# A change to a kernel

A Trainium2 kernel in raw Bass. Each change is traced through the code before it is run; then its result is given, and at the end why.

## The inputs

From the reference program:

~~~python
D_MODEL = 1024
BATCH = 1
SEQ = 512
DEPTH = 2
MIX_WIDTH = D_MODEL
A_HEADS = 4
A_HEAD_DIM = MIX_WIDTH // 2 // A_HEADS
A_WIDTH = A_HEADS * A_HEAD_DIM
B_HEADS = 4
B_HEAD_DIM = MIX_WIDTH // 2 // B_HEADS
B_WIDTH = B_HEADS * B_HEAD_DIM
IN_AB = A_WIDTH + 2 * B_WIDTH
CONV_WIDTH = 31
POOL_WINDOWS = (2, 4, 8, 16)
C_GROUPS = len(POOL_WINDOWS)
C_GROUP_DIM = D_MODEL // C_GROUPS
D_FF = int(math.ceil((8 * D_MODEL / 3) / 256) * 256)
N_EVEN = (DEPTH + 1) // 2
N_ODD = DEPTH // 2
RMS_EPS = 1e-6
LN_EPS = 1e-5
GRID_W = 64
CTX_LEN = 256
N_MIXERS = 2
BLOCK = 128
WINDOW = 128
HEAD_DIM = 64
A_HEADS_2 = D_MODEL // HEAD_DIM
A_KV_HEADS = max(1, A_HEADS_2 // 8)
B_HEADS_2 = D_MODEL // (2 * HEAD_DIM)
D_FF_2 = 4 * D_MODEL
N_MOD = 6
ROPE_BASE = 10000.0
SUBLN_EPS = 1e-5
NEG_INF = -1e30
DEEPNORM_ALPHA = (2 * DEPTH) ** 0.25
DEEPNORM_BETA = (8 * DEPTH) ** -0.25
N_A_LAYERS = (DEPTH + 1) // 2
N_B_LAYERS = DEPTH // 2
_drawn_inputs = setup_inputs
def setup_inputs(seed=0):
    out = dict(first_inputs(seed))
    for name, value in second_inputs(seed + 1).items():
        if name != "x":
            out[name + "_2"] = value
    return out
def setup_inputs(seed=0):
    import zlib
    import numpy as np
    out = dict(_drawn_inputs(seed))
    spreads = {}
    factors = {'conv_b': 3.7,
     'conv_ln_b': 7.282,
     'ctx_2': 3.409,
     'b_ada_2': 3.13,
     'a_wq_2': 5.403,
     'a_wk_2': 5.316,
     'a_sink_2': 8.0,
     'b_lq1_2': 64.0,
     'b_lk1_2': 64.0,
     'b_lq2_2': 8.0,
     'b_lk2_2': 64.0,
     'b_subln_g_2': 8.0}
    for name, (base, spread) in spreads.items():
        noise = np.random.default_rng([zlib.crc32(name.encode()), seed]).standard_normal(out[name].shape)
        drawn = base * np.exp(spread * noise) if base else spread * noise
        out[name] = __import__('jax').numpy.asarray(drawn.astype(out[name].dtype))
    for name, factor in factors.items():
        out[name] = (out[name] * factor).astype(out[name].dtype)
    return out
~~~

## The kernel

This version passes the check below. Parts that the changes do not touch are left out, as marked.

~~~python
import math
from contextlib import ExitStack
import numpy as np
import concourse.bass as bass
import concourse.mybir as mybir
F32 = mybir.dt.float32
F32R = mybir.dt.float32r
BF16 = mybir.dt.bfloat16
ALU = mybir.AluOpType
ACT = mybir.ActivationFunctionType
AX_X = mybir.AxisListType.X
P = 128
D = 1024
KT = D // P
T = 512
C = 256
TT = T + C
BLK = 2048
HALF = BLK // 2
# ... lines 20 to 22 left out
DH = 64
# ... lines 24 to 29 left out
D_FF = 2816
FF_IT = D_FF // 256
D_FF2 = 4096
ML_IT = D_FF2 // 256
# ... lines 34 to 39 stand in the diff
LAM_INIT = 0.8 - 0.6 * math.exp(-0.3)
SCALE = DH ** -0.5
NEG = -1e30
SUB_SCALE = 2.0 ** -40
# ... lines 44 to 48 left out
LEAD = 3
# ... lines 50 to 52 left out
X_ONLY = [(0, T)]
X_CTX = [(0, T), (T, C)]
PASSES = {"l1": [(0, 1)], "l2": [(0,), (1,)], "l3": [(0,)], "n5": [(0, 1)]}
B_WIN = 0
B_WOUT = B_WIN + 6
FF_BLOCKS = 5 * FF_IT + 2
B_FF = [B_WOUT + 4, B_WOUT + 4 + FF_BLOCKS + 1]
B_POOL = B_FF[0] + FF_BLOCKS
# ... lines 61 to 69 left out
B_ML = [B_ML0, B_ML1]
def is_ada(b):
    for first in B_FF:
        at = b - first
# ... lines 74 to 80 left out
SPLITS = [0]
# ... lines 82 to 84 left out
ADA_GROUP = 32
# ... lines 86 to 96 left out
def build(nc, ins, out):
    ctx = ExitStack()
    with ctx:
# ... lines 100 to 102 left out
        def share(signal, phases):
            before = 0
            for phase, n in phases.items():
                shared[f"{phase}_{signal}"] = (signal, before)
                before += n
        with_ctx = ["l1", "l2"]
        norms = ["n1", "n2", "n3", "n4", "n5", "l1", "l2", "l3", "l4"]
        tiles = {n: KT for n in norms}
        share("sq", tiles)
# ... lines 112 to 118 stand in the diff
        share("mu", {n: 1 for n in norms[5:]})
        share("d", {"l1": 2 * KT, "l2": 2 * KT, "l3": KT, "l4": KT})
# ... lines 121 to 127 stand in the diff
                shared[f"{phase}_up"] = (f"{kind}_up", (2 if kind == "ff" else 1) * steps * n)
                shared[f"{phase}_down"] = (f"{kind}_down", (KT - 2) * steps * n)
                shared[f"{phase}_dfree"] = (f"{kind}_dfree", (KT * steps + 8) * n)
        for n in range(2):
            shared[f"ff{n}_ada"] = ("ada", ADA_PAIRS * n)
            shared[f"ff{n}_sel"] = ("ada_sel", ADA_PAIRS * n)
            shared[f"ff{n}_arow"] = ("ada_row", 2 * ADA_PAIRS * n)
        sems = {}
        def sem(name):
            name = shared.get(name, (name, 0))[0]
            if name not in sems:
                sems[name] = ctx.enter_context(nc.semaphore(name))
# ... lines 140 to 145 stand in the diff
        Ahi = sb("Ahi", [P, KT, TT], F32R)
        Ahi_at = nc.sbuf_base - 4 * KT * TT
        Alo = sb("Alo", [P, KT, TT], F32R)
        whi = sb("whi", [P, RING, BLK], F32R)
        raw = sb("raw", [P, RING, BLK])
        wlo = nc.alloc_sbuf_tensor_at("wlo", [P, RING, BLK], F32R, offset=nc.sbuf_base - 4 * RING * BLK)
        tmp = sb("tmp", [P, 4, TT])
        std = sb("std", [P, TT])
        std_r = nc.alloc_sbuf_tensor_at("std_r", [P, TT], F32R, offset=nc.sbuf_base - 4 * TT)
        rstd = sb("rstd", [P, TT])
# ... lines 156 to 158 left out
        ones = sb("ones", [P, P])
        epsr = sb("epsr", [P, 3])
        modT = sb("modT", [P, 2, N_MOD * KT, 2])
# ... lines 162 to 170 left out
        ARENA = 16128
# ... lines 172 to 185 left out
        csil, _ = carve(ARENA - KT * ADA_GROUP, KT, ADA_GROUP)
        halves, HALVES_END = carve(H_END, 2, TT)
        dft, at = carve(0, 2, QT, T)
        upad, at = carve(at, 4, UP)
        conv, at = carve(at, 4, T)
        pf, at = carve(at, 4, T)
        zz, at = carve(at, 2, QT * 256)
        csd, at = carve(at, 256)
        fmap, at = carve(at, 4 * P)
        csm, at = carve(at, 4, 256)
        assert at <= ARENA - KT * ADA_GROUP
        hp, at = carve(0, KT, HPAD)
        pa, at = carve(at, 2, HPAD)
        pb, at = carve(at, 2, HPAD)
        assert at <= H_END
        icnt, at = carve(HALVES_END, 4, T)
        arow, at = carve(at, 2, 256)
        assert at <= ARENA - KT * ADA_GROUP
        O, O_END = carve(0, KT, TT)
        cosq, at = carve(HALVES_END, T)
        sinq, at = carve(at, T)
# ... lines 207 to 211 left out
        ptA0, at = carve(O_END, 5, T)
        vcur, at = carve(at, NTT, DH)
        assert at <= H_END
        kd, at = carve(base, 2, TT)
        vA, at = carve(at, NTT, P)
# ... lines 217 to 226 left out
        aT, at = carve(O_END, NTT, T)
        assert at <= H_END
        vB, at = carve(H_END, NTT, 256)
        assert at == HALVES_END
        q0 = nc.alloc_sbuf_tensor_at("q0", [P, KT, TT], F32R, offset=arena_at)
        at = base - 2 * P
# ... lines 233 to 237 left out
        ps = ctx.enter_context(nc.psum_tensor("ps", [P, 8, 512], F32))
# ... lines 239 to 245 left out
        def v(name, i, n=1):
            a = _cols[name][0] + i
            return vec[:, a:a + n]
# ... lines 249 to 283 left out
        def _(pool):
            def split(s, half, loaded, nth):
                part = slice(half * HALF, (half + 1) * HALF)
# ... lines 287 to 307 left out
            def split_swiglu(f):
                B0 = B_FF[f]
# ... lines 310 to 324 left out
            pool.wait_ge(*when("w_split", SPLITS[B_POOL + 1]))
            for k in range(6):
                pool.wait_ge(*when("pool_hi", k + 1))
                pool.tensor_tensor(Alo[:, k, 0:T], tmp[:, k % 4, 0:T], Ahi[:, k, 0:T], ALU.subtract).then_inc(sem("pool_lo"), 1)
            split_swiglu(1)
            split_run(B_KV, ring_end(B_WOA))
            with pool.Fori(0, 2) as g:
                for u in range(N_UNITS):
# ... lines 333 to 336 left out
                    pool.tensor_scalar(prob, prob, sm[:, u % 8, 2:3], 1.0, ALU.mult, ALU.mult).then_inc(sem("pA"), 1)
            def norm_residual(name, use, cols):
                width = sum(n for _, n in cols)
                pool.wait_ge(*when(f"{name}_m", len(cols) * KT))
                for i in range(KT + 1):
                    if i < KT:
                        pool.tensor_tensor(X[:, i, 0:width], X[:, i, 0:width], rstd[:, 0:width], ALU.mult).then_inc(sem(f"{name}_y"), 1)
                    if i >= 1:
                        pool.wait_ge(*when(f"{name}_y", i))
                        pool.tensor_scalar(X[:, i - 1, 0:width], X[:, i - 1, 0:width], rg[:, use, i - 1:i], rb[:, use, i - 1:i], ALU.mult,
                                           ALU.add).then_inc(sem(f"{name}_res"), 1)
# ... lines 348 to 352 left out
            norm_residual("l3", 3, X_ONLY)
            split_run(ring_end(B_ML1 + 2), N_BLOCKS)
        @block.tensor
        def _(pe):
            def product(dst, cols, b, off, rhs, k, kn):
                mm = None
                for w, part in ((whi, 0), (whi, 1), (wlo, 0)):
                    for c, (c0, n) in enumerate(cols):
                        mm = pe.matmul(dst[c], w[:, b % RING, off:off + P], rhs(k, part, c0, n),
                                       start=(k == 0 and w is whi and part == 0), stop=(k == kn - 1 and w is wlo))
                return mm
            def a_rhs(k, part, c0, n):
# ... lines 365 to 371 stand in the diff
                    for n, (ws, at) in enumerate(blocks):
                        if k % 4 == 0:
                            pe.wait_ge(*when("w_split", ws + (k // 4 + 1)))
                        for j in range(2):
                            mm = product(dsts[2 * n + j], cols, at, k * 256 + j * P, a_rhs, k, KT)
                            if j == 0 and k == KT - 1:
# ... lines 378 to 385 stand in the diff
                    for c, (c0, n) in enumerate(cols):
                        mm = pe.matmul(ps[:, bank + c, 0:n], ones[:, :], src(k)[:, c0:c0 + n],
                                       start=(k == 0), stop=(k == KT - 1))
                    mm.then_inc(sem(name), 1)
            def squares(k):
                return tmp[:, k % 4, :]
            def rms(name, bank=0):
                column_sums(f"{name}_sum", bank, X_ONLY, squares, f"{name}_sq")
            def layernorm(name, cols, x_ready, x_before, bank=0):
                for k in range(KT):
                    pe.wait_ge(*when(x_ready, x_before + k + 1))
                    for c, (c0, n) in enumerate(cols):
                        mm = pe.matmul(ps[:, bank + c, 0:n], ones[:, :], X[:, k, c0:c0 + n],
                                       start=(k == 0), stop=(k == KT - 1))
                mm.then_inc(sem(f"{name}_mu"), 1)
# ... lines 401 to 407 stand in the diff
                for i in ((0, 2, 3) if ready else range(4)):
# ... lines 409 to 415 stand in the diff
            win = [(SPLITS[B_WIN + i], B_WIN + i) for i in range(6)]
            banks = [[ps[:, j, :]] for j in range(8)]
            columns("win_done", win[0:2], X_ONLY, banks[0:4], "n1_out")
            columns("win_done", win[2:3], X_ONLY, banks[4:6])
            columns("win_done", win[3:4], X_ONLY, banks[6:8])
            pe.wait_ge(*when("u", 2))
            columns("win_done", win[4:5], X_ONLY, banks[0:2])
            columns("win_done", win[5:6], X_ONLY, banks[2:4])
# ... lines 424 to 449 left out
            for h in range(4):
                pe.wait_ge(*when("conv", h + 1))
                pe.matmul(ps[:, 4 + h, :], ones[:, :], conv[:, h, :], start=True, stop=True).then_inc(sem("cmu"), 1)
            for h in range(4):
                pe.wait_ge(*when("csq", h + 1))
                if h == 0:
# ... lines 456 to 475 stand in the diff
                if m % 4 == 0:
                    pe.wait_ge(*when("w_split", ws + (m // 4 + 1)))
                pe.wait_ge(*when(f"{name}_dfree", 8 * i + (m + 9 - slots)))
                dst = [ps[:, 4 + len(cols) * (m % slots) + c, 0:n] for c, (_, n) in enumerate(cols)]
# ... lines 480 to 491 stand in the diff
                def down(i, at, slot, more):
# ... lines 493 to 502 stand in the diff
                    down(i, at + 4, s, more)
                with pe.Fori(0, FF_IT // 3) as p:
                    for s in range(3):
                        step(3 * p + s, B0 + 4 + 5 * s, s, FF_SPLITS * p, 5 * p)
                for i in range(FF_IT // 3 * 3, FF_IT - 1):
                    step(i, B0 + 4 + 5 * i, i % 3)
                i = FF_IT - 1
                b = B0 + 4 + 5 * i
                pe.wait_ge(*when(f"{name}_ada", i + 1))
                for e in range(2):
# ... lines 513 to 522 stand in the diff
                    pe.wait_ge(*when("w_split", SPLITS[B_POOL] + g // 2 + 1))
                pe.wait_ge(*(when("pool_lo", 2 * g + 2) if g < 3 else when("pool_last", 2)))
                for m in range(2):
                    j = 2 * g + m
                    for k in range(2):
# ... lines 528 to 535 stand in the diff
            for k in range(KT):
                mm = product([ps[:, 0, :], ps[:, 1, 0:C]], X_CTX, B_KV + 1, k * 256, a_rhs, k, KT)
            mm.then_inc(sem("w_used"), 2)
            pe.wait_ge(*when("kvA_evac", 3))
# ... lines 540 to 543 left out
            dense("qA", B_WQA, X_CTX, None)
            def window_scores(u, g, e, h, n):
                q = qs[4 * e + h][:, n * P:(n + 1) * P]
                mid = 2 * (u % 2) * 512 + 512
                first, last = window(n)
# ... lines 549 to 590 left out
            with pe.Fori(0, 2) as g:
                pe.wait_ge(*when("ks", g + 1))
                for u in range(N_UNITS + LEAD + 3):
# ... lines 594 to 602 left out
                    four, part = divmod(u - LEAD - 4, 4)
# ... lines 604 to 608 left out
            def mlp(l, name, cols, ready):
                B0 = B_ML[l]
                slots = 4 // len(cols)
                dsts = [[ps[:, j * len(cols) + c, 0:n] for c, (_, n) in enumerate(cols)] for j in range(2)]
# ... lines 613 to 716 left out
        def _(act):
            def copy(dst, src, scale=1.0):
                return act.activation(dst, src, ACT.Copy, scale=scale)
            def norm_squares(name, src, ready, before, each, width):
                for k in range(KT):
                    if ready == "x":
                        act.wait_ge(*when(f"x{k // 4}", 16))
                    else:
                        act.wait_ge(*when(ready, before + each * (k + 1)))
                    if k >= 4:
                        act.wait_ge(*when(f"{name}_sum", k - 3))
                    act.activation(tmp[:, k % 4, 0:width], src[:, k, 0:width], ACT.Square).then_inc(sem(f"{name}_sq"), 1)
            def norm_std(name, bank, cols, eps):
                act.wait_ge(*when(f"{name}_sum", KT))
                for c, (c0, n) in enumerate(cols):
                    act.activation(std[:, c0:c0 + n], ps[:, bank + c, 0:n], ACT.Sqrt, scale=1.0 / D,
                                   bias=epsr[:, eps:eps + 1]).then_inc(sem(f"{name}_std"), 1)
            def split_hi(name, src, ready, each, width):
                for k in range(KT):
                    act.wait_ge(*when(ready, each * (k + 1)))
# ... lines 737 to 742 stand in the diff
                if split:
                    split_hi(name, normed, f"{name}_y", 1, T)
            def split_hi_modulated(name, use, cols):
                for nth, part in enumerate(PASSES[name]):
                    for k in range(KT):
                        act.wait_ge(*when(f"{name}_m", len(part) * (nth * KT + k + 1)))
                        for c in part:
                            c0, n = cols[c]
                            mm = act.activation(Ahi[:, k, c0:c0 + n], tmp[:, k % 4, c0:c0 + n], ACT.Identity,
                                                bias=s2[:, use, k, c:c + 1])
                        mm.then_inc(sem(f"{name}_hi"), 1)
            def layernorm(name, cols, bank, use):
# ... lines 755 to 768 left out
            for t, j in enumerate((2, 3, 6, 7)):
                if j % 2:
                    act.wait_ge(*block_used(B_WIN + j // 2))
                else:
                    act.wait_ge(*when("win_done", j // 2 + 1))
                act.activation(tmp[:, t, 0:T], ps[:, j, :], ACT.Sigmoid).then_inc(sem("sig"), 1)
            act.wait_ge(*when("csm_done", 1))
            for c in range(2):
                copy(csm[:, :, c * P:(c + 1) * P], ps[:, 4 + c, :].rearrange("p (h e) -> p h e", h=HEADS_A)).then_inc(sem("csm"), 1)
            for h in range(HEADS_A):
                j = 8 + h
                if j % 2:
                    act.wait_ge(*block_used(B_WIN + j // 2))
                else:
                    act.wait_ge(*when("win_done", j // 2 + 1))
                copy(pf[:, h, :], ps[:, h, :]).then_inc(sem("pf"), 1)
            def fourier_mid(h):
# ... lines 786 to 789 left out
                copy(zz[:, h % 2, :], psf[:, zb:zb + 1024]).then_inc(sem("z"), 1)
            def fourier_out(h):
                act.wait_ge(*when("y_done", h + 1))
                copy(Ahi[:, h, 0:T], ps[:, h, :]).then_inc(sem("mix_hi"), 1)
# ... lines 794 to 800 left out
            act.wait_ge(*when("csil", 1))
            act.activation(csil[:, :, 0:2], v("c", 0, 2 * KT).rearrange("p (k s) -> p k s", s=2), ACT.Silu).then_inc(sem("csil"), 1)
            for h in range(4):
                act.wait_ge(*when("cd", h + 1))
                act.activation(tmp[:, h, 0:T], conv[:, h, :], ACT.Square).then_inc(sem("csq"), 1)
            for h in range(4):
                act.wait_ge(*when("cvar", h + 1))
                act.activation(pf[:, h, :], ps[:, h, :], ACT.Sqrt, scale=1.0 / P, bias=epsr[:, 1:2]).then_inc(sem("cstd"), 1)
            for h in range(4):
                act.wait_ge(*when("cy", h + 1))
                act.activation(tmp[:, h, 0:T], conv[:, h, :], ACT.Silu, bias=v("conv_ln_b", h)).then_inc(sem("csilu"), 1)
# ... lines 812 to 836 stand in the diff
                        step(3 * p + s + 1, 15 * p + (B0 + 4 + 5 * s), (s + 1) % 3, False)
# ... lines 838 to 855 stand in the diff
                for q in range(4):
                    mm = copy(swap[32 * q:32 * q + 32, slot, :], src[32 * (q ^ 1):32 * (q ^ 1) + 32, :], scale)
                return mm
            act.wait_ge(*when("tables", 16 * 5))
            copy(maskb[:, 0, :], ident[:, :]).then_inc(sem("maskb"), 1)
            copy(maskb[:, 1:3, :], masks).then_inc(sem("maskb"), 1)
            for j in range(2):
                if j:
                    act.wait_ge(*block_used(B_KV))
                else:
                    act.wait_ge(*when("kvA_done", 1))
                bank = 4 + 2 * j
                copy(kd[:, j, T:TT], ps[:, bank + 1, 0:C])
                swap_halves(swapA, j, ps[:, bank, :], 1.0).then_inc(sem("kvA_swap"), 1)
            act.wait_ge(*block_used(B_KV + 1))
            copy(vT[:, 0:T], ps[:, 0, :])
            copy(vT[:, T:TT], ps[:, 1, 0:C]).then_inc(sem("kvA_evac"), 1)
            for j in range(8):
                if j % 2:
                    act.wait_ge(*block_used(B_WQA + j // 2))
                else:
                    act.wait_ge(*when("qA_done", j // 2 + 1))
                bank = 2 * (j % 4)
# ... lines 879 to 883 left out
                swap_halves(swapA, j % 2, ps[:, bank, :], SCALE).then_inc(sem("qA_swap"), 1)
            act.sem_inc(sem("ptA"), 2)
            act.sem_inc(sem("sA_free"), 2)
            with act.Fori(0, 2) as g:
                def take_query(e, h):
                    half = slice(DH * (h % 2), DH * (h % 2) + DH)
                    copy(qs[4 * e + h][half], O[half, bass.ds(4 * g + (2 * e + h // 2), 1), :].rearrange("p a t -> p (a t)")).then_inc(sem("qs_hi"), 1)
                act.wait_ge(*when("kvA_evac", 2))
                copy(kh[:, :], kd[:, bass.ds(g, 1), :].rearrange("p a t -> p (a t)")).then_inc(sem("ks_hi"), 1)
# ... lines 893 to 929 left out
            def mlp(l, name, cols):
                B0 = B_ML[l]
# ... lines 932 to 1034 left out
        def _(dve):
# ... lines 1036 to 1038 left out
            def norm_rstd(name, n_std, width):
                dve.wait_ge(*when(f"{name}_std", n_std))
                dve.reciprocal(rstd[:, 0:width], std[:, 0:width]).then_inc(sem(f"{name}_rstd"), 1)
                dve.wait_ge(*when(f"{name}_rstd", 1))
# ... lines 1043 to 1045 left out
            def rms(name, g):
                norm_rstd(name, 1, T)
                for k in range(KT + 1):
                    if k < KT:
                        scaled(name, k, g, tmp[:, k % 4, 0:T]).then_inc(sem(f"{name}_y"), 1)
                    if k >= 1:
                        split_lo(f"{name}_out", f"{name}_hi", k - 1, tmp[:, (k - 1) % 4, 0:T], T)
# ... lines 1053 to 1089 left out
            dve.memset(csil, 0.0).then_inc(sem("csil"), 1)
            dve.wait_ge(*when("vec", 16))
            pairs = v("lq1", 0, 4 * DH).rearrange("p (i s d) -> p i s d", i=2, s=2)
            products = rstd[:, T:T + 2 * DH].rearrange("p (i d) -> p i d", i=2)
            dve.tensor_tensor(products, pairs[:, :, 0], pairs[:, :, 1], ALU.mult).then_inc(sem("lam"), 1)
            dve.wait_ge(*when("lam", 1))
            dve.tensor_reduce(lamt[:, 0:2], products, AX_X, ALU.add).then_inc(sem("lam"), 1)
            rms("n1", ("mix_g", 0))
            dve.wait_ge(*when("lam", 3))
            dve.tensor_tensor(lamt[:, 4:5], lamt[:, 2:3], lamt[:, 3:4], ALU.subtract).then_inc(sem("lam"), 1)
            dve.wait_ge(*when("lam", 4))
            dve.tensor_scalar(lamt[:, 5:6], lamt[:, 4:5], LAM_INIT, -1.0, ALU.add, ALU.mult).then_inc(sem("lam"), 1)
            dve.tensor_scalar(lamt[:, 6:7], v("subln_g", 0), 1.0 - LAM_INIT, SUB_SCALE, ALU.mult, ALU.mult).then_inc(sem("lam"), 1)
            dve.wait_ge(*when("upad", 1))
            w = _cols["conv_w"][0]
            for first in (0, 2):
                pair = (first, first + 1)
                for t in pair:
                    dve.wait_ge(*when("sig", t + 1))
                    dve.tensor_tensor(upad[:, t, PADC:PADC + T], ps[:, 2 * first + t % 2, :], tmp[:, t, 0:T],
                                      ALU.mult).then_inc(sem("u"), 1)
                dve.wait_ge(*when("u", first + 2))
                for t in pair:
                    dve.tensor_scalar(conv[:, t, :], upad[:, t, 0:T], vec[:, w + t * TAPS:w + t * TAPS + 1], v("conv_b", t),
                                      ALU.mult, ALU.add).then_inc(sem("tap"), 1)
                taps = first * (TAPS - 1)
                with dve.Fori(1, TAPS - 1) as tap:
                    for t in pair:
                        dve.wait_ge(*when("tap", 2 * tap + (taps + t - first - 1)))
                        dve.scalar_tensor_tensor(out=conv[:, t, :], in0=upad[:, t, bass.ds(tap, T)],
                                                 scalar=vec[:, bass.ds(tap + (w + t * TAPS), 1)], in1=conv[:, t, :],
                                                 op0=ALU.mult, op1=ALU.add).then_inc(sem("tap"), 1)
                for t in pair:
                    last = w + t * TAPS + TAPS - 1
                    dve.wait_ge(*when("tap", taps + 2 * (TAPS - 1) + t - first - 1))
                    dve.scalar_tensor_tensor(out=conv[:, t, :], in0=upad[:, t, TAPS - 1:TAPS - 1 + T], scalar=vec[:, last:last + 1],
                                             in1=conv[:, t, :], op0=ALU.mult, op1=ALU.add).then_inc(sem("conv"), 1)
# ... lines 1127 to 1129 left out
            dve.tensor_reduce(sel[:, :], ident[:, :].rearrange("p (g c) -> p c g", g=P // ADA_GROUP)[:, 0:2, :], AX_X,
                              ALU.add).then_inc(sem("sel"), 1)
            for h in range(4):
                dve.wait_ge(*when("cmu", h + 1))
                dve.scalar_tensor_tensor(out=conv[:, h, :], in0=ps[:, 4 + h, :], scalar=-1.0 / P, in1=conv[:, h, :],
                                         op0=ALU.mult, op1=ALU.add).then_inc(sem("cd"), 1)
            for h in range(4):
                dve.wait_ge(*when("cstd", h + 1))
                dve.reciprocal(pf[:, h, :], pf[:, h, :]).then_inc(sem("crstd"), 1)
                dve.wait_ge(*when("crstd", h + 1))
                dve.wait_ge(*when("cd", h + 1))
                dve.scalar_tensor_tensor(out=conv[:, h, :], in0=conv[:, h, :], scalar=v("conv_ln_g", h), in1=pf[:, h, :],
# ... lines 1142 to 1170 stand in the diff
                                      ALU.subtract).then_inc(sem(f"{name}_h"), 1)
                def add_down(i, b_d, m):
                    if m % 4 == 3:
                        dve.wait_ge(*when("w_used", 2 * b_d + (m // 4 + 1)))
                    else:
                        dve.wait_ge(*when(f"{name}_down", 6 * i + (m - m // 4 + 1)))
                    dve.wait_ge(*when(f"{name}_dfree", 8 * i + m + 1))
# ... lines 1178 to 1192 stand in the diff
                    for s in range(3):
                        step(3 * p + s, 15 * p + (B0 + 4 + 5 * s), (s + 1) % 3)
                for i in range(FF_IT // 3 * 3, FF_IT - 1):
                    step(i, B0 + 4 + 5 * i, (i + 1) % 3)
# ... lines 1197 to 1204 stand in the diff
            dve.wait_ge(*when("icnt", 16))
            n_win = 0
            for g in range(4):
                for k in (2 * g, 2 * g + 1):
                    scaled("n3", k, ("mix_g", KT), hp[:, k, PADP:PADP + T]).then_inc(sem("hp"), 1)
# ... lines 1210 to 1213 left out
                for d in range(g + 1):
                    dst = (pa, pb)[d % 2]
# ... lines 1216 to 1218 left out
                    dve.tensor_tensor(dst[:, :, 0:width], src[:, :, 0:width], src[:, :, 1 << d:(1 << d) + width],
                                      ALU.add).then_inc(sem("win"), 1)
# ... lines 1221 to 1225 left out
                for m in range(2):
                    dve.tensor_tensor(other[:, m, 0:T], src[:, m, start:start + T], icnt[:, g, :], ALU.mult).then_inc(sem("win"), 1)
                n_win += 2
                dve.wait_ge(*when("win", n_win))
                if g >= 2:
                    dve.wait_ge(*when("pool_lo", 2 * g - 2))
                dve.tensor_tensor(tmp[:, 2 * (g % 2):2 * (g % 2) + 2, 0:T], other[:, :, 0:T],
                                  hp[:, 2 * g:2 * g + 2, PADP:PADP + T], ALU.subtract).then_inc(sem("pool_y"), 1)
# ... lines 1234 to 1248 stand in the diff
                    (1, 3, ("ln1_g", KT), ("ln1_b", KT))]
            for use, (layer, shift, gain, bias) in enumerate(uses):
                sc = modT[:, layer, (shift + 1) * KT:(shift + 2) * KT, :]
                dve.tensor_scalar(s1[:, use, :, :], sc, 1.0, None, ALU.add).then_inc(sem("mods"), 1)
                dve.tensor_scalar(rg[:, use, :], v(*gain, KT), ALPHA, None, ALU.mult).then_inc(sem("mods"), 1)
                if bias:
                    dve.tensor_scalar(rb[:, use, :], v(*bias, KT), ALPHA, None, ALU.mult).then_inc(sem("mods"), 1)
                else:
                    dve.tensor_copy(s2[:, use, :, :], modT[:, layer, shift * KT:(shift + 1) * KT, :]).then_inc(sem("mods"), 1)
            dve.wait_ge(*when("mods", 12))
            for use, (layer, shift, gain, bias) in enumerate(uses[1:], 1):
                for src in range(2):
                    dve.tensor_tensor(s2[:, use, :, src], s1[:, use, :, src], v(*bias, KT), ALU.mult).then_inc(sem("mods"), 1)
            dve.wait_ge(*when("mods", 18))
            for use, (layer, shift, gain, bias) in enumerate(uses):
                if bias:
                    dve.tensor_tensor(s2[:, use, :, :], s2[:, use, :, :], modT[:, layer, shift * KT:(shift + 1) * KT, :],
                                      ALU.add).then_inc(sem("mods"), 1)
                for src in range(2 if bias else 1):
                    dve.tensor_tensor(s1[:, use, :, src], s1[:, use, :, src], v(*gain, KT), ALU.mult).then_inc(sem("mods"), 1)
            dve.wait_ge(*when("mods", 28))
            dve.wait_ge(*when("tables", 16 * 5))
            norm_rstd("n5", 1, T)
            for k in range(KT + 1):
                if k < KT:
                    modulated("n5", 0, k, 0, 0, 0, T)
                    dve.tensor_scalar(tmp[:, k % 4, T:TT], X[:, k, T:TT], s1[:, 0, k, 1:2], None, ALU.mult).then_inc(sem("n5_m"), 1)
# ... lines 1276 to 1278 left out
            for k in range(KT):
                dve.tensor_scalar(X[:, k, T:TT], X[:, k, T:TT], ALPHA, None, ALU.mult)
                dve.scalar_tensor_tensor(out=X[:, k, 0:T], in0=X[:, k, 0:T], scalar=rg[:, 0, k:k + 1], in1=rstd[:, 0:T],
                                         op0=ALU.mult, op1=ALU.mult).then_inc(sem("n5_res"), 1)
            def rotate(dst, src, scale, half, plain_sem, rot_sem, out_sem):
                dve.scalar_tensor_tensor(out=dst, in0=src, scalar=scale, in1=cosq, op0=ALU.mult,
                                         op1=ALU.mult).then_inc(sem(plain_sem[0]), 1)
                dve.tensor_tensor(half, half, sinq, ALU.mult).then_inc(sem(rot_sem[0]), 1)
                dve.wait_ge(*when(plain_sem[0], plain_sem[1]))
                dve.wait_ge(*when(rot_sem[0], rot_sem[1]))
                dve.tensor_tensor(dst, dst, half, ALU.add).then_inc(sem(out_sem), 1)
# ... lines 1290 to 1303 left out
            with dve.Fori(0, 2) as g:
# ... lines 1305 to 1324 left out
                for u in range(N_UNITS + LEAD + 4):
# ... lines 1326 to 1339 left out
                    four, part = divmod(u - LEAD - 7, 4)
# ... lines 1341 to 1355 left out
            def mlp(l, name, cols):
                B0 = B_ML[l]
                width = sum(n for _, n in cols)
                dve.sem_inc(sem(f"{name}_dfree"), 8)
                def hidden(i, j, first=False):
                    dve.wait_ge(*when(f"{name}_relu", 2 * i + j + 1))
                    if not first:
                        dve.wait_ge(*when(f"{name}_h", 2 * i + j - 1))
                    r = tmp[:, 2 + j, 0:width]
                    dve.tensor_tensor(tmp[:, j, 0:width], r, r, ALU.mult).then_inc(sem(f"{name}_mul"), 1)
# ... lines 1366 to 1402 left out
            with dve.Fori(0, 4) as st:
# ... lines 1404 to 1409 left out
                def query_lo(m):
                    dve.wait_ge(*when("qkB_hi", 4 * st + m + 1))
                    for t in range(2):
                        rows = slice(DH * t, DH * t + DH)
# ... lines 1414 to 1418 left out
                def key_lo(m):
                    dve.wait_ge(*when("qkB_hi", 4 * st + 3 + m))
                    for t in range(2):
                        rows, other = slice(DH * t, DH * t + DH), slice(DH - DH * t, 2 * DH - DH * t)
# ... lines 1423 to 1499 left out
def constants():
# ... lines 1501 to 1507 left out
    both = np.stack([np.cos(ang), -np.sin(ang)])
# ... lines 1509 to 1526 left out
def stream(a):
    blocks = []
# ... lines 1529 to 1531 left out
    for f in range(2):
        ada = by_inputs(a["w_ada_2"][f])
        gate, up, down = by_inputs(a["ffn_w_gate"][f]), by_inputs(a["ffn_w_up"][f]), by_hidden(a["ffn_w_down"][f])
# ... lines 1535 to 1589 left out
~~~

## The check

Each version is built for the chip and then run in the instruction-level simulator with its race detector on. The run must end, and the outputs must be finite and agree with the reference within bounds. A version can fail by a data race, a semaphore race, a deadlock, NaN or inf, wrong values, a read of memory that it has not written, or a refusal by the build. The simulator fills memory that was never written with NaN and refuses most reads of bytes that still belong to an earlier tile.

## Change 1, to the kernel above

~~~diff
--- before.py
+++ after.py
@@ -34,6 +34,7 @@
 N_MOD = 6
 ADA_PAIRS = N_MOD * D // 512
 RMS_EPS = 1e-6
+SUM_LAG = 2
 LN_EPS = 1e-5
 N_SMALL = 2
 ALPHA = 4.0 ** 0.25
@@ -112,7 +113,7 @@
         share("sum", tiles)
         share("std", {n: 2 if n in with_ctx else 1 for n in norms})
         share("rstd", {n: 1 for n in norms})
-        share("y", {n: KT for n in norms if n not in ("n3", "n5")})
+        share("y", {n: KT for n in norms if n not in ("n2", "n3", "n4", "n5")})
         for signal in ("hi", "out"):
             share(signal, {n: 2 * KT if n == "l2" else KT for n in norms if n not in ("n3", "l4")})
         share("m", {"n5": 2 * KT, "l1": 2 * KT, "l2": 2 * KT, "l3": KT})
@@ -121,7 +122,7 @@
         share("res", {"n5": KT, "l1": KT, "l2": KT, "l3": KT, "l4": KT})
         for kind, steps in (("ff", FF_IT), ("ml", ML_IT)):
             pair = (kind + "0", kind + "1")
-            for signal in ("silu" if kind == "ff" else "relu", "mul", "hi", "h"):
+            for signal in ("silu" if kind == "ff" else "relu", "mul", "hi", "h", *(("gate", "lin") if kind == "ff" else ())):
                 for n, phase in enumerate(pair):
                     shared[f"{phase}_{signal}"] = (f"{kind}_{signal}", 2 * steps * n)
             for n, phase in enumerate(pair):
@@ -140,6 +141,10 @@
             return sems[name]
         def when(name, count):
             return sem(name), count + shared.get(name, (name, 0))[1]
+        def read_by(k):
+            if k % 4 == 3:
+                return when("w_used", 2 * (B_WOUT + 3) + k // 4 + 1)
+            return when("wout_read", k + 1 - k // 4)
         def block_used(b):
             return when("w_used", 2 * b + 2)
         X = sb("X", [P, KT, TT])
@@ -365,7 +370,7 @@
                 return (Ahi, Alo)[part][:, k, c0:c0 + n]
             def h_rhs(slot):
                 return lambda k, part, c0, n: (hhi, hlo)[part][:, slot, k, c0:c0 + n]
-            def columns(name, blocks, cols, dsts, ready=None):
+            def columns(name, blocks, cols, dsts, ready=None, sums=None, read=None):
                 for k in range(KT):
                     if ready:
                         pe.wait_ge(*when(ready, k + 1))
@@ -378,8 +383,15 @@
                                 mm.then_inc(sem(name), 1)
                             if j == 1 and k == 3 and n == 0:
                                 mm.then_inc(sem("w_used"), 1)
+                            if j == 1 and k % 4 != 3 and read:
+                                mm.then_inc(sem(read), 1)
                             if j == 1 and k == KT - 1:
                                 mm.then_inc(sem("w_used"), 2 if n else 1)
+                    if sums and k >= SUM_LAG:
+                        sums(k - SUM_LAG)
+                if sums:
+                    for k in range(KT - SUM_LAG, KT):
+                        sums(k)
             def column_sums(name, bank, cols, src, src_ready):
                 for k in range(KT):
                     pe.wait_ge(*when(src_ready, k + 1))
@@ -401,7 +413,7 @@
                 column_sums(f"{name}_sum", bank + 2, cols, squares, f"{name}_sq")
             def done(mm, name, ends_block):
                 mm.then_inc(sem("w_used" if ends_block else name), 2 if ends_block else 1)
-            def dense(name, b0, cols, ready, first_two=True):
+            def dense(name, b0, cols, ready, read=None):
                 slots = 8 // len(cols)
                 dst = [[ps[:, (j % slots) * len(cols) + c, 0:n] for c, (_, n) in enumerate(cols)] for j in range(8)]
                 blocks = [(SPLITS[b0 + i], b0 + i) for i in range(4)]
@@ -409,7 +421,8 @@
                     both = bool(ready) and i == 0
                     if 2 * i + 2 > slots:
                         pe.wait_ge(*when(f"{name}_evac", 2 * i + 2 - slots))
-                    columns(f"{name}_done", blocks[i:i + 1 + both], cols, dst[2 * i:], ready if both else None)
+                    columns(f"{name}_done", blocks[i:i + 1 + both], cols, dst[2 * i:], ready if both else None,
+                            read=read if i == 3 else None)
             pe.wait_ge(*when("setup", 1))
             rms("n1")
             pe.wait_ge(*when("n1_std", 1))
@@ -456,20 +469,20 @@
                     pe.wait_ge(*when("mix_out", 4))
                 pe.matmul(ps[:, h, :], ones[:, :], tmp[:, h, 0:T], start=True, stop=True).then_inc(sem("cvar"), 1)
             pe.wait_ge(*when("cstd", 4))
-            dense("wout", B_WOUT, X_ONLY, "mix_out")
-            def ada(at, e, rounds=0):
+            dense("wout", B_WOUT, X_ONLY, "mix_out", "wout_read")
+            def ada(at, e, rounds=0, bank=6):
                 for half in range(2):
                     pe.wait_ge(*when(f"raw{at % RING}{half}", 16 * rounds + (16 * (at // RING) + 16)))
                     for g in range(4):
                         k = 4 * half + g
-                        mm = pe.matmul(ps[ADA_GROUP * g:ADA_GROUP * (g + 1), 6 + e, 0:256], csil[:, k, :],
+                        mm = pe.matmul(ps[ADA_GROUP * g:ADA_GROUP * (g + 1), bank + e, 0:256], csil[:, k, :],
                                        raw[:, at % RING, k * 256:(k + 1) * 256], start=(half == 0), stop=(half == 1),
                                        skip_group_check=True)
                     mm.then_inc(sem("w_used"), 1)
-            def ada_select(name, pairs):
+            def ada_select(name, pairs, bank=6):
                 pe.wait_ge(*when(f"{name}_arow", 2 * pairs))
                 for j in range(4):
-                    mm = pe.matmul(ps[:, 6, 2 * j:2 * j + 2], arow[:, j // 2, (j % 2) * P:(j % 2 + 1) * P],
+                    mm = pe.matmul(ps[:, bank, 2 * j:2 * j + 2], arow[:, j // 2, (j % 2) * P:(j % 2 + 1) * P],
                                    sel[:, :], start=True, stop=True)
                 mm.then_inc(sem(f"{name}_sel"), 1)
             def down_job(name, i, ws, at, m, rhs, cols, slots):
@@ -480,12 +493,18 @@
                 for k in range(2):
                     mm = product(dst, cols, at, m // 4 * HALF + k * 512 + m % 4 * P, rhs, k, 2)
                 mm.then_inc(sem("w_used" if m % 4 == 3 else f"{name}_down"), 1)
-            def swiglu(f, name, ready):
+            def swiglu(f, name, norm, evac):
                 B0 = B_FF[f]
+                def sums(k):
+                    pe.wait_ge(*when(f"{norm}_sq", k + 1))
+                    if k == 0:
+                        pe.wait_ge(*when(evac, 7))
+                    pe.matmul(ps[:, 6, :], ones[:, :], tmp[:, k % 4, 0:T], start=(k == 0),
+                              stop=(k == KT - 1)).then_inc(sem(f"{norm}_sum"), 1)
                 def up(i, at, more, rounds):
                     for part in range(2):
                         ada(at + 2 * part, part, rounds)
-                        pe.wait_ge(*when(f"{name}_silu" if part == 0 else f"{name}_mul", 2 * i))
+                        pe.wait_ge(*when(f"{name}_gate" if part == 0 else f"{name}_lin", 2 * i))
                         columns(f"{name}_up", [(more + SPLITS[at + 2 * part + 1], at + 2 * part + 1)], X_ONLY,
                                 banks[2 * part:2 * part + 2])
                     ada_select(name, i + 1)
@@ -493,10 +512,11 @@
                     pe.wait_ge(*when(f"{name}_h", 2 * i + 2))
                     for m in range(KT):
                         down_job(name, i, more + SPLITS[at], at, m, h_rhs(slot), X_ONLY, 2)
+                pe.wait_ge(*when(evac, 6))
                 for e in range(2):
-                    ada(B0 + e, e)
-                columns(f"{name}_up", [(SPLITS[b], b) for b in (B0 + 2, B0 + 3)], X_ONLY, banks[0:4], ready)
-                ada_select(name, 1)
+                    ada(B0 + e, e, bank=4)
+                columns(f"{name}_up", [(SPLITS[b], b) for b in (B0 + 2, B0 + 3)], X_ONLY, banks[0:4], f"{norm}_out", sums)
+                ada_select(name, 1, bank=4)
                 def step(i, at, s, more=0, rounds=0):
                     pe.wait_ge(*when(f"{name}_ada", i + 1))
                     up(i + 1, at, more, rounds)
@@ -513,10 +533,9 @@
                     ada(b + e, e)
                 ada_select(name, i + 2)
                 down(i, b + 2, i % 3, 0)
-            rms("n2")
             pe.wait_ge(*when("csil", 2))
             pe.wait_ge(*when("sel", 1))
-            swiglu(0, "ff0", "n2_out")
+            swiglu(0, "ff0", "n2", "wout_evac")
             rms("n3")
             for g in range(4):
                 if g % 2 == 0:
@@ -528,8 +547,7 @@
                         mm = product([ps[:, j, :]], X_ONLY, B_POOL, g // 2 * HALF + k * 512 + g % 2 * 256 + m * P,
                                      lambda k, part, c0, n: a_rhs(2 * g + k, part, c0, n), k, 2)
                     mm.then_inc(sem("w_used" if j % 4 == 3 else "pool_done"), 1)
-            rms("n4")
-            swiglu(1, "ff1", "n4_out")
+            swiglu(1, "ff1", "n4", "pool_evac")
             rms("n5")
             columns("kvA_done", [(SPLITS[B_KV], B_KV)], X_CTX, [[ps[:, 4, :], ps[:, 5, 0:C]], [ps[:, 6, :], ps[:, 7, 0:C]]], "n5_out")
             pe.wait_ge(*when("w_split", SPLITS[B_KV + 2]))
@@ -737,6 +755,21 @@
                     copy(Ahi[:, k, 0:width], src(k)).then_inc(sem(f"{name}_hi"), 1)
             def normed(k):
                 return tmp[:, k % 4, 0:T]
+            def rms_of_sums(name, g, ready, free):
+                def square(k):
+                    if k >= 4:
+                        act.wait_ge(*when(f"{name}_sum", k - 3))
+                    act.activation(tmp[:, k % 4, 0:T], X[:, k, 0:T], ACT.Square).then_inc(sem(f"{name}_sq"), 1)
+                for k in range(KT):
+                    act.wait_ge(*ready(k))
+                    if free:
+                        act.wait_ge(*free(k))
+                    copy(Ahi[:, k, 0:T], X[:, k, 0:T], v(g[0], g[1] + k)).then_inc(sem(f"{name}_hi"), 1)
+                    if k < 4:
+                        square(k)
+                for k in range(4, KT):
+                    square(k)
+                norm_std(name, 6, X_ONLY, 0)
             def rms(name, bank, ready, before, split=True):
                 norm_squares(name, X, ready, before, 1, T)
                 norm_std(name, bank, X_ONLY, 0)
@@ -812,25 +845,23 @@
             for h in range(4):
                 act.wait_ge(*when("csilu", h + 1))
                 copy(Ahi[:, 4 + h, 0:T], tmp[:, h, 0:T]).then_inc(sem("mix_hi"), 1)
-            def swiglu(f, name):
+            def swiglu(f, name, norm):
                 B0 = B_FF[f]
-                def rows(b_a, gap):
+                def rows(b_a, gap, bank=6):
                     for e in range(2):
                         act.wait_ge(*block_used(b_a + gap * e))
-                        copy(arow[:, e, :], ps[:, 6 + e, 0:256]).then_inc(sem(f"{name}_arow"), 1)
+                        copy(arow[:, e, :], ps[:, bank + e, 0:256]).then_inc(sem(f"{name}_arow"), 1)
                 def step(i, b, slot, first):
-                    rows(b, 1 if first else 2)
+                    if not first:
+                        rows(b, 2)
                     for j in range(2):
-                        if j:
-                            act.wait_ge(*block_used(b + 2 if first else b + 1))
-                        else:
-                            act.wait_ge(*when(f"{name}_up", 2 * i + 1))
-                        if not first:
-                            act.wait_ge(*when(f"{name}_mul", 2 * i + j - 1))
-                        act.activation(tmp[:, 2 + j, 0:T], ps[:, j, :], ACT.Silu).then_inc(sem(f"{name}_silu"), 1)
+                        act.wait_ge(*when(f"{name}_gate", 2 * i + j + 1))
+                        act.activation(tmp[:, 2 + j, 0:T], tmp[:, 2 + j, 0:T], ACT.Silu).then_inc(sem(f"{name}_silu"), 1)
                     for j in range(2):
                         act.wait_ge(*when(f"{name}_mul", 2 * i + j + 1))
                         copy(hhi[:, slot, j, 0:T], tmp[:, j, 0:T]).then_inc(sem(f"{name}_hi"), 1)
+                rows(B0, 1, 4)
+                rms_of_sums(*norm)
                 step(0, B0, 0, True)
                 with act.Fori(0, FF_IT // 3) as p:
                     for s in range(3):
@@ -838,18 +869,16 @@
                 for i in range(FF_IT // 3 * 3 + 1, FF_IT):
                     step(i, B0 + 5 * i - 1, i % 3, False)
                 rows(B0 + 4 + 5 * (FF_IT - 1), 1)
-            rms("n2", 0, "wout_evac", 0)
             act.dma_start(icnt.rearrange("p a b -> p (a b)"), ins["icnt"]).then_inc(sem("icnt"), 16)
-            swiglu(0, "ff0")
+            swiglu(0, "ff0", ("n2", ("ffn_g", 0), lambda k: when("wout_evac", k + 1), read_by))
             rms("n3", 0, "ff0_dfree", 8 * FF_IT, split=False)
             for k in range(KT):
                 act.wait_ge(*when("pool_y", k // 2 + 1))
                 copy(Ahi[:, k, 0:T], tmp[:, k % 4, 0:T]).then_inc(sem("pool_hi"), 1)
             act.wait_ge(*when("pool_lo", 6))
-            rms("n4", 0, "pool_evac", 0)
             for name, dst in (("cosq", cosq), ("sinq", sinq), ("masks", masks.rearrange("p a k -> p (a k)"))):
                 act.dma_start(dst, ins[name]).then_inc(sem("tables"), 16)
-            swiglu(1, "ff1")
+            swiglu(1, "ff1", ("n4", ("ffn_g", KT), lambda k: when("pool_evac", 2 * (k // 2) + 2), None))
             rms("n5", 0, "ff1_dfree", 8 * FF_IT, split=False)
             split_hi_modulated("n5", 0, X_CTX)
             def swap_halves(swap, slot, src, scale):
@@ -1142,29 +1171,48 @@
                                          op0=ALU.mult, op1=ALU.mult).then_inc(sem("cy"), 1)
             for h in range(4):
                 split_lo("mix_out", "mix_hi", 4 + h, tmp[:, h, 0:T], T)
-            for j in range(8):
-                if j % 2:
-                    dve.wait_ge(*block_used(B_WOUT + j // 2))
-                else:
-                    dve.wait_ge(*when("wout_done", j // 2 + 1))
-                dve.tensor_tensor(X[:, j, 0:T], ps[:, j, :], X[:, j, 0:T], ALU.add).then_inc(sem("wout_evac"), 1)
-            def swiglu(f, name):
+            def split_lo_gained(name, k, g):
+                dve.wait_ge(*when(f"{name}_hi", k + 1))
+                dve.scalar_tensor_tensor(out=Alo[:, k, 0:T], in0=X[:, k, 0:T], scalar=v(g[0], g[1] + k), in1=Ahi[:, k, 0:T],
+                                         op0=ALU.mult, op1=ALU.subtract).then_inc(sem(f"{name}_out"), 1)
+            for j in range(10):
+                if j < 8:
+                    if j % 2:
+                        dve.wait_ge(*block_used(B_WOUT + j // 2))
+                    else:
+                        dve.wait_ge(*when("wout_done", j // 2 + 1))
+                    dve.tensor_tensor(X[:, j, 0:T], ps[:, j, :], X[:, j, 0:T], ALU.add).then_inc(sem("wout_evac"), 1)
+                if j == 5:
+                    for k in range(6):
+                        split_lo_gained("n2", k, ("ffn_g", 0))
+                if j >= 8:
+                    split_lo_gained("n2", j - 2, ("ffn_g", 0))
+            def swiglu(f, name, norm):
                 B0 = B_FF[f]
                 dve.sem_inc(sem(f"{name}_dfree"), 8)
-                def mods(pair):
+                def mods(pair, bank=6):
                     dve.wait_ge(*when(f"{name}_sel", pair + 1))
                     a = _cols["b_ada"][0] + f * 2 * N_MOD * KT
-                    dve.tensor_tensor(modT[:, f, bass.ds(4 * pair, 4), :].rearrange("p k s -> p (k s)"), ps[:, 6, 0:8],
+                    dve.tensor_tensor(modT[:, f, bass.ds(4 * pair, 4), :].rearrange("p k s -> p (k s)"), ps[:, bank, 0:8],
                                       vec[:, bass.ds(8 * pair + a, 8)], ALU.add).then_inc(sem(f"{name}_ada"), 1)
-                def hidden(i, b_u, j, first=False):
+                def scaled_gate(i, b_g, j):
+                    if j:
+                        dve.wait_ge(*block_used(b_g))
+                    else:
+                        dve.wait_ge(*when(f"{name}_up", 2 * i + 1))
+                    dve.tensor_tensor(tmp[:, 2 + j, 0:T], ps[:, j, :], rstd[:, 0:T], ALU.mult).then_inc(sem(f"{name}_gate"), 1)
+                def scaled_up(i, b_u, j, first=False):
                     if j:
                         dve.wait_ge(*block_used(b_u))
                     else:
                         dve.wait_ge(*when(f"{name}_up", 2 * i + 2))
-                    dve.wait_ge(*when(f"{name}_silu", 2 * i + j + 1))
                     if not first:
                         dve.wait_ge(*when(f"{name}_h", 2 * i + j - 1))
-                    dve.tensor_tensor(tmp[:, j, 0:T], ps[:, 2 + j, :], tmp[:, 2 + j, 0:T], ALU.mult).then_inc(sem(f"{name}_mul"), 1)
+                    dve.tensor_tensor(tmp[:, j, 0:T], ps[:, 2 + j, :], rstd[:, 0:T], ALU.mult).then_inc(sem(f"{name}_lin"), 1)
+                def hidden(i, j):
+                    dve.wait_ge(*when(f"{name}_silu", 2 * i + j + 1))
+                    dve.wait_ge(*when(f"{name}_lin", 2 * i + j + 1))
+                    dve.tensor_tensor(tmp[:, j, 0:T], tmp[:, j, 0:T], tmp[:, 2 + j, 0:T], ALU.mult).then_inc(sem(f"{name}_mul"), 1)
                 def hidden_lo(i, slot, j):
                     dve.wait_ge(*when(f"{name}_hi", 2 * i + j + 1))
                     dve.tensor_tensor(hlo[:, slot, j, 0:T], tmp[:, j, 0:T], hhi[:, slot, j, 0:T],
@@ -1178,15 +1226,24 @@
                     dve.tensor_tensor(X[:, m, 0:T], ps[:, 4 + m % 2, :], X[:, m, 0:T], ALU.add).then_inc(sem(f"{name}_dfree"), 1)
                 def step(i, b, slot):
                     for j in range(2):
-                        hidden(i + 1, b + 3, j)
+                        scaled_gate(i + 1, b + 1, j)
+                    for j in range(2):
+                        scaled_up(i + 1, b + 3, j)
+                    for j in range(2):
+                        hidden(i + 1, j)
                     mods(i + 1)
                     for m in range(KT):
                         add_down(i, b + 4, m)
                         if m < 2:
                             hidden_lo(i + 1, slot, m)
+                norm_rstd(norm, 1, T)
                 for j in range(2):
-                    hidden(0, B0 + 3, j, True)
-                mods(0)
+                    scaled_gate(0, B0 + 2, j)
+                for j in range(2):
+                    scaled_up(0, B0 + 3, j, True)
+                for j in range(2):
+                    hidden(0, j)
+                mods(0, 4)
                 for j in range(2):
                     hidden_lo(0, 0, j)
                 with dve.Fori(0, FF_IT // 3) as p:
@@ -1197,8 +1254,7 @@
                 mods(FF_IT)
                 for m in range(KT):
                     add_down(FF_IT - 1, B0 + FF_BLOCKS - 1, m)
-            rms("n2", ("ffn_g", 0))
-            swiglu(0, "ff0")
+            swiglu(0, "ff0", "n2")
             for a in (0, PADP + T):
                 dve.memset(hp[:, :, a:a + PADP], 0.0).then_inc(sem("hp"), 1)
             norm_rstd("n3", 1, T)
@@ -1234,15 +1290,19 @@
             for k in (6, 7):
                 dve.wait_ge(*when("pool_hi", k + 1))
                 dve.tensor_tensor(Alo[:, k, 0:T], tmp[:, k % 4, 0:T], Ahi[:, k, 0:T], ALU.subtract).then_inc(sem("pool_last"), 1)
-            for j in range(8):
-                if j % 4 == 3:
-                    dve.wait_ge(*when("w_used", 2 * B_POOL + j // 4 + 1))
-                else:
-                    dve.wait_ge(*when("pool_done", j - j // 4 + 1))
-                dve.scalar_tensor_tensor(out=X[:, j, 0:T], in0=ps[:, j, :], scalar=v("pool_scale", j), in1=X[:, j, 0:T],
-                                         op0=ALU.mult, op1=ALU.add).then_inc(sem("pool_evac"), 1)
-            rms("n4", ("ffn_g", KT))
-            swiglu(1, "ff1")
+            for g in range(6):
+                if g < 4:
+                    for j in (2 * g, 2 * g + 1):
+                        if j % 4 == 3:
+                            dve.wait_ge(*when("w_used", 2 * B_POOL + j // 4 + 1))
+                        else:
+                            dve.wait_ge(*when("pool_done", j - j // 4 + 1))
+                        dve.scalar_tensor_tensor(out=X[:, j, 0:T], in0=ps[:, j, :], scalar=v("pool_scale", j), in1=X[:, j, 0:T],
+                                                 op0=ALU.mult, op1=ALU.add).then_inc(sem("pool_evac"), 1)
+                if 1 <= g < 5:
+                    for k in (2 * g - 2, 2 * g - 1):
+                        split_lo_gained("n4", k, ("ffn_g", KT))
+            swiglu(1, "ff1", "n4")
             dve.wait_ge(*when("ff0_ada", ADA_PAIRS))
             dve.wait_ge(*when("ff1_ada", ADA_PAIRS))
             uses = [(0, 0, ("final_g", 0), None), (0, 3, ("ln1_g", 0), ("ln1_b", 0)), (1, 0, ("ln2_g", 0), ("ln2_b", 0)),
~~~

### Trace

Step 1. Hunks in order.
- `SUM_LAG = 2` is added. `share("y")` drops n2 and n4. `gate` and `lin` are shared at 2*steps*n.
- `read_by(k)` maps to `w_used` or `wout_read`.
- `columns` gains `sums` and `read`. `dense` passes `read` for i == 3.
- `ada` and `ada_select` take `bank`, so the first pair uses banks 4 and 5.
- PE `swiglu` waits `evac` 6, runs `ada` in banks 4/5, runs up columns in banks 0-3, and sums into bank 6. PE `rms("n2")` and `rms("n4")` go.
- ACT gets `rms_of_sums`. `swiglu` there runs `rows(B0, 1, 4)` first, then the sums, then the steps. SiLU now works in place on tmp[2+j].
- DVE gets `split_lo_gained`, skewed evacuation loops for wout and pool, `scaled_gate`, `scaled_up`, and a new `hidden`.

Step 2. `wout_read` counts. With `read`, block B_WOUT+3 runs as n = 0. At j == 1, k = 0,1,2,4,5,6 give `wout_read` 1 to 6. k = 3 and k = 7 each increment `w_used` once. `read_by` asks for k+1-k//4, that is 1,2,3 and 4,5,6, and for 2*(B_WOUT+3)+1 or +2 at k = 3 and 7. The counts agree. The last of `product`'s matmuls carries the increment, and TensorE matmuls complete in program order per the Trainium skill's TensorE page. So Ahi[k] and Alo[k] are both free when ACT overwrites Ahi[k]; DVE's write of Alo[k] follows through `n2_hi`.

Step 3. Shared counts. n2 and n4 no longer increment `y`, and the table drops them. `hi`, `out`, `sq` and `sum` get 8 each; `std` and `rstd` get 1 each. `ff_gate` and `ff_lin` get 22 per phase (11 steps times 2), matching the offset 2*FF_IT for ff1.

Step 4. Could n2 lock up? DVE adds j = 0..5, reaching `wout_evac` 6, and only then calls `split_lo_gained("n2", 0, ...)`, which waits `n2_hi` 1. PE waits `pe.wait_ge(*when(evac, 6))`, which is met. PE runs `ada` for B0 and B0+1 in banks 4/5, whose readers j = 4,5 are done. ACT's `rows(B0, 1, 4)` then passes `block_used(B0)` and `block_used(B0 + 1)`.
ACT copies k = 0..5 (evac counts 1..6 are present) and squares 0..3 with no sum wait. DVE finishes out 1..6 and adds j = 6 and 7, giving evac 8. PE at k = 2 runs `sums(0)`: sq 1 present, evac 7 arrives. ACT copies k = 6 and 7; DVE at j = 8,9 emits out 7 and 8. `square(4)` waits sum 1, `square(7)` waits sum 4, and PE `sums(4)` at k = 6 waits sq 5, which needs only sum 1. The n2 chain drains.

Step 5. Does bank 6 collide afterwards? ACT `norm_std` reads it. PE's next `ada` into bank 6 follows `when(f"{name}_ada", 1)`, which DVE's `mods(0, 4)` gives after `norm_rstd` waited on std. That orders bank 6. The same wait orders bank 4: `mods(0, 4)` has read it before `down_job` m = 0 writes it.

Step 6. tmp and the steady state. `scaled_gate` writes tmp[2+j] after std, hence after all eight sums. For i = 1, PE waits gate 2 before writing banks 0-1 and lin 2 before banks 2-3; those are DVE's reads for i = 0. For a middle trip i = 5 the counts are 10 and 10, likewise. When DVE overwrites tmp[2+j] for i+1, its reader is the previous `hidden`; `hidden_lo` has since waited `hi`, whose copy ACT issued only after waiting that `hidden`'s `mul`, and ACT's silu was awaited before `hidden`. tmp[j] overwrites wait `h` 2i+j-1; the `h` instruction follows the `hi` copy. These hold.

Step 7. Now n4, with the other skew. The question is whether DVE reaches evac 6 before it first waits on ACT. The loop is `for g in range(6)`.
- g = 0: adds j = 0 and 1, `pool_evac` = 2. `1 <= g` is false.
- g = 1: adds j = 2 (`pool_done` 3) and j = 3 (`w_used`), `pool_evac` = 4. Then `if 1 <= g < 5` holds, with k in (0, 1), so `split_lo_gained("n4", 0, ...)` executes `dve.wait_ge(*when("n4_hi", 1))`.
DVE stands there with `pool_evac` at 4.

Step 8. Who gives `n4_hi` 1? Only ACT's `copy(Ahi[:, k, 0:T], ...)` in `rms_of_sums`. The shared `hi` base for n4 is 16 (n1 and n2, 8 each), so 17 is needed, and earlier phases leave exactly 16. In ACT's program `rms_of_sums(*norm)` comes after `rows(B0, 1, 4)`, whose first line is `act.wait_ge(*block_used(b_a + gap * e))`, i.e. `w_used` 2*B_FF[1]+2. The `copy` for k = 0 itself would need only evac 2; the rows ahead of it are what hold it back.

Step 9. Who gives that `w_used`? PE increments it in block order, and the needed values come from `ada(B0 + e, e, bank=4)`. PE's queue has `pe.wait_ge(*when(evac, 6))` before it, with evac = "pool_evac". The value is 4; increments 5 and 6 come from DVE j = 4 and 5 at g = 2, behind the blocked wait. The ring is:
DVE waits `n4_hi` 17, ACT waits `w_used`, PE waits `pool_evac` 6, and that waits on DVE.
Could another increment release it? `pool_evac` is incremented only in this DVE loop, and the pool matmuls' `w_used` increments belong to B_POOL, below block B_FF[1]. Nothing releases it, on any schedule.

Step 10. Remaining n4 facts. Ahi[k] is free after `pool_evac` 2*(k//2)+2, since group g's products read only 2g and 2g+1; `pool_lo` 6 is awaited for the GpSimd readers. New operands are legal: each DVE op with PSUM has a single PSUM tensor input, and `split_lo_gained` reads SBUF only. Nothing fails earlier in those lines. The total semaphore count rests partly on omitted lines; only three new names appear.

Step 11. Weighing. Phase n2 carries the same waits but begins its splits at evac 6, so it runs through. Phase n4 begins them at evac 4, two short of what PE needs before `ada`. The stall is certain and met right after the pool mixer; no race or wrong value was found ahead of it. The forecast is a hang with DVE, ACT and PE in a cycle.

Verdict before the run: it deadlocks (chance of passing: 3 in 100).

### Result

The version deadlocked.

~~~text
DeadlockException: Deadlock detected!
simulate(): machine quiescent with 29 timeline(s) still parked — deadlock:
  core 0 I-11274: parked on SemWait { wait: SyncWait { sync_type: semaphore, id: 207, ant_name: Some("hi"), wait_mode: sem_ge_imm, wait_value: Some(17), wait_reg: None }, receive_overhead_ns: 7 }
  core 0 I-13833: parked on SemWait { wait: SyncWait { sync_type: semaphore, id: 112, ant_name: Some("w_used"), wait_mode: sem_ge_reg, wait_value: None, wait_reg: Some("SP_tmp_120") }, receive_overhead_ns: 0 }
  core 0 I-3103: parked on SemWait { wait: SyncWait { sync_type: semaphore, id: 160, ant_name: Some("pool_evac"), wait_mode: sem_ge_imm, wait_value: Some(6), wait_reg: None }, receive_overhead_ns: 12 }
  core 0 I-461: parked on SemWait { wait: SyncWait { sync_type: semaphore, id: 107, ant_name: Some("raw20"), wait_mode: sem_ge_imm, wait_value: Some(384), wait_reg: None }, receive_overhead_ns: 8 }
[cut]
~~~

## Trying a fix

Steps 7 to 9 found this ring: `hi` 17 is DVE's `n4_hi` 1, `pool_evac` 6 is TensorE's wait before `ada`, and `w_used` holds ACT's `rows`. The first n4 split must follow j = 5, as `range(6)` allows with a lag of two groups.

~~~diff
--- before.py
+++ after.py
@@ -1300,6 +1300,6 @@
                         dve.scalar_tensor_tensor(out=X[:, j, 0:T], in0=ps[:, j, :], scalar=v("pool_scale", j), in1=X[:, j, 0:T],
                                                  op0=ALU.mult, op1=ALU.add).then_inc(sem("pool_evac"), 1)
-                if 1 <= g < 5:
-                    for k in (2 * g - 2, 2 * g - 1):
+                if g >= 2:
+                    for k in (2 * g - 4, 2 * g - 3):
                         split_lo_gained("n4", k, ("ffn_g", KT))
             swiglu(1, "ff1", "n4")
~~~

At g = 2 the adds bring `pool_evac` to 6 before the first wait on `n4_hi`, so TensorE, ACT and DVE can proceed in turn. Splits 0 to 7 still occur once each, in order; only splits 0 and 1 precede adds 6 and 7, and `sums(0)` follows two columns. No count or space changes. The n2 phase already ran with this order of waits; the remaining risk is a fault in ff1 or later that the hang hid. Chance of passing: 90 in 100.

The patched version passed the check.

The run confirms that the ring is gone and all later phases pass; no chip was run. The patch cures the fault. n4's splits start one group later, so two of them, not four, precede adds 6 and 7.

"must follow j = 5" holds while ACT's `rows(B0, 1, 4)` comes first; moving it behind the copies would be another way. The message's `w_used` wait names `SP_tmp_120`, not ACT. `sums(0)` follows three columns, k = 0 to 2.

## Why change 1 failed

Before an in-order queue stands at a wait, it must have reached every count that the other queues need in order to answer that wait. Before the change, DVE made all eight `pool_evac` adds before its first wait on ACT in n4. ACT's `rows` came after its n4 squares, so that wait was never held behind `ada`.

A chip would hang too: the Trainium skill's page on debugging hangs lists unsatisfiable semaphore waits as a cause.

The trace in hindsight. The forecast was right, and steps 7 to 9 decided it.

Recounting the `read_by` targets 1 to 6, the offset 22, the `pool_done` 3 at j = 2, and the n2 chain agrees with the code.

That the n2 chain drains, argued in step 4, is borne out by the first stop, which lies past n2's last `hi` count of 16. The steady loop of step 6 and the operand checks of step 10 fit the patched version, which passed. Step 10 says that its semaphore total rests partly on omitted lines.

To carry over. When evacuation is interleaved with work that waits on another engine, compare the count reached at each such wait with every threshold the other queues need before they can answer it. Do this for each caller of a shared helper, since here n2 started at 6 and n4 at 4.
